# A change to a kernel

A Trainium2 kernel in Tile. Each change is traced through the code before it is run; then its result is given, and at the end why.

## The inputs

From the reference program:

~~~python
D_MODEL = 1024
BATCH = 1
SEQ = 512
DEPTH = 1
LN_EPS = 1e-5
RMS_EPS = 1e-6
GLA_HEADS = 4
GLA_DK = D_MODEL // 2
GLA_DV = D_MODEL
GLA_HK = GLA_DK // GLA_HEADS
GLA_HV = GLA_DV // GLA_HEADS
GLA_GATE_RANK = 16
GLA_TAU = 16.0
GLA_CHUNK = 64
MLA_HEADS = 8
MLA_Q_RANK = 384
MLA_KV_RANK = 256
MLA_NOPE = 128
MLA_ROPE = 64
MLA_V = 128
MLA_QK = MLA_NOPE + MLA_ROPE
ROPE_THETA = 10000.0
Q_BLOCK = 128
D_FF = 4 * D_MODEL
N_BRANCH = 2
DEEPNORM_ALPHA = (2.0 * DEPTH) ** 0.25
DEEPNORM_BETA = (8.0 * DEPTH) ** -0.25
IN_SPLITS = (GLA_DK, GLA_DK, GLA_DV, GLA_DV, GLA_GATE_RANK, MLA_Q_RANK, MLA_KV_RANK + MLA_ROPE, N_BRANCH * D_MODEL)
D_IN = sum(IN_SPLITS)
kernel_name = 'hybrid_gla_mla_deepnorm_block'
~~~

The reference program's inputs, by name, type and shape:

~~~text
x: float32 [1, 512, 1024]
positions: int32 [1, 512]
ln_in_g: float32 [1024]
ln_in_b: float32 [1024]
w_in: float32 [1, 1024, 5840]
w_gla_a2: float32 [1, 16, 512]
b_gla_a2: float32 [1, 512]
gla_norm_g: float32 [1, 1024]
w_o_gla: float32 [1, 1024, 1024]
q_a_norm_g: float32 [1, 384]
w_q_b: float32 [1, 384, 1536]
kv_a_norm_g: float32 [1, 256]
w_kv_b: float32 [1, 256, 2048]
w_o_mla: float32 [1, 1024, 1024]
b_gate: float32 [1, 2048]
w_out: float32 [1, 1024, 1024]
ln1_g: float32 [1, 1024]
ln1_b: float32 [1, 1024]
w_ff1: float32 [1, 1024, 4096]
w_ff2: float32 [1, 4096, 1024]
ln2_g: float32 [1, 1024]
ln2_b: float32 [1, 1024]
~~~

## The kernel

This version passes the check below. Parts that the changes do not touch are left out, as marked.

~~~python
import math
from contextlib import ExitStack
import numpy as np
import concourse.bass as bass
import concourse.tile as tile
from concourse import mybir
from concourse._compat import with_exitstack
F32 = mybir.dt.float32
F32R = mybir.dt.float32r
BF = mybir.dt.bfloat16
I32 = mybir.dt.int32
U8 = mybir.dt.uint8
AF = mybir.ActivationFunctionType
ALU = mybir.AluOpType
AX = mybir.AxisListType
P = 128
T = 512
D = 1024
NT = T // P
NK = D // P
LN_EPS = 1e-5
RMS_EPS = 1e-6
GH = 4
HV = 256
MH = 8
QR = 384
KVR = 256
NOPE = 128
ROPE = 64
HQ = NOPE + ROPE
DFF = 4 * D
ALPHA = 2.0 ** 0.25
C_Q, C_K, C_V, C_R, C_A, C_G = 0, 512, 1024, 2048, 3072, 3792
LAT = 720
LQ = 16
LKV = 400
LKR = 656
MAGIC = 12582912.0
# ... lines 39 to 41 left out
PI_F = float(np.nextafter(np.float32(math.pi), np.float32(0.0)))
LEVELS = (1, 2, 4, 8, 16, 32, 64)
PACK_A = P + 2 * NK
PACK_B = 3 + 2 + NK + GH + 2 * NK + 2 * NK + P + 32
@with_exitstack
def tile_hybrid_block(ctx: ExitStack, tc: tile.TileContext, I, out, dbg=None):
    nc = tc.nc
    dbg = dbg or {}
    consts = ctx.enter_context(tc.tile_pool(name="consts", bufs=1))
    pa = ctx.enter_context(tc.tile_pool(name="pa", bufs=32))
    pb = ctx.enter_context(tc.tile_pool(name="pb", bufs=22))
    sm = ctx.enter_context(tc.tile_pool(name="sm", bufs=4))
    pm = ctx.enter_context(tc.tile_pool(name="pm", bufs=4, space=bass.MemoryType.PSUM))
    px = ctx.enter_context(tc.tile_pool(name="px", bufs=4, space=bass.MemoryType.PSUM))
    uid = [0]
    def nm(s):
        uid[0] += 1
        return f"{s}_{uid[0]}"
    TAG_C = ('h0', 'qn', 'PT1', 'res', 'bc', 'T1', 'T2')
    TAG_W = {'wraw': 3, 'whi': 2, 'wlo': 2}
    def A(shape, dt=F32, n="a"):
        tag, bufs = ("C", 8) if n in TAG_C else (n, TAG_W[n]) if n in TAG_W else ("A", 24)
        return pa.tile(shape, dt, tag=tag, bufs=bufs, name=nm(n))
    def B(shape, dt=F32, n="b"):
        return pb.tile(shape, dt, tag="B", name=nm(n))
    def S(shape, dt=F32, n="s"):
        return sm.tile(shape, dt, tag=n, name=nm(n))
    def MM(n="mm"):
        return pm.tile([P, T], F32, tag="mm", name=nm(n))
    def PX(shape=(P, T), dt=F32, n="px"):
        return px.tile(list(shape), dt, tag="px", name=nm(n))
    def f(ap):
        return ap.bitcast(F32)
    act = nc.scalar.activation
    vtt = nc.vector.tensor_tensor
    vts = nc.vector.tensor_scalar
    stt = nc.vector.scalar_tensor_tensor
    gtt = nc.gpsimd.tensor_tensor
    mm = nc.tensor.matmul
    def bcast_row(name):
        t = A([P, D], F32, "bc")
        src = I[name]
        nc.scalar.dma_start(t, bass.AP(tensor=src.tensor, offset=src.offset, ap=[[0, P], [1, D]]))
        return t
    def split(src, hi, lo, scale=None):
        if scale is None:
            act(hi, src, AF.Copy)
            return vtt(lo, src, f(hi), op=ALU.subtract)
        else:
            act(hi, src, AF.Copy, scale=scale)
            return stt(lo, src, scale, f(hi), op0=ALU.mult, op1=ALU.subtract)
    ca = consts.tile([P, PACK_A], F32, name="ca")
    nc.scalar.dma_start(ca, I["c_pack_a"])
    xt = []
    def load_x(*tts):
        for tt in tts:
            t = A([P, D], F32, "x")
            for c in (slice(0, T), slice(T, D)) if tt < 2 else (slice(0, D),):
                nc.sync.dma_start(t[:, c], I["x"][tt * P:(tt + 1) * P, c])
            xt.append(t)
    load_x(0, 1)
    ident = ca[:, 0:P]
    g_in = ca[:, P:P + NK]
    b_in = ca[:, P + NK:P + 2 * NK]
    mhalf = consts.tile([P, 8], F32, name="mhalf")
    nc.vector.memset(mhalf, -0.5)
    identr = consts.tile([P, P], F32R, name="identr")
    ones = consts.tile([P, P], F32R, name="ones")
    cmask = consts.tile([P, T], F32, name="cmask")
    stream = []
    st = {"dma": 0, "spl": 0, "gates": ()}
    DMA_AHEAD, SPLIT_AHEAD = 2, 1
    def plan(name, c0, n, k_lo=0, k_hi=None, heads=None, res=False, per=2):
        w = I[name]
        K = w.shape[0] // P
        k_hi = K if k_hi is None else k_hi
        idx = []
        for k0 in range(k_lo, k_hi, per):
            nk = min(per, k_hi - k0)
            if heads is None:
                src = w.rearrange("(k p) n -> p k n", p=P)
                dmas = [(slice(0, nk), src[:, k0:k0 + nk, c0:c0 + n], None)]
            else:
                hw, h0, nh = heads
                src = w.rearrange("(k p) (h c) -> p k h c", p=P, c=hw)
                cw = n // nh
                dmas = [(kk, src[:, k0 + kk, h0:h0 + nh, c0:c0 + cw], cw) for kk in range(nk)]
            idx.append(len(stream))
            stream.append({"dmas": dmas, "nk": nk, "n": n, "res": res})
        return {"idx": idx, "nk": k_hi - k_lo, "per": per}
    def pump(i):
        while st["dma"] < min(len(stream), i + 1 + DMA_AHEAD):
            e = stream[st["dma"]]
            st["dma"] += 1
            if "src" in e:
                continue
            raw = A([P, e["nk"], T * 2 // e["nk"]], F32, "wraw")
            for sl, src, cw in e["dmas"]:
                dst = raw[:, sl, :e["n"]]
                if cw is not None:
                    dst = dst.rearrange("p (h c) -> p h c", c=cw)
                nc.sync.dma_start(dst, src)
            e["raw"] = raw
        while st["spl"] < min(len(stream), i + 2 + SPLIT_AHEAD):
            e = stream[st["spl"]]
            if st["spl"] > i + e.get("ahead", SPLIT_AHEAD) and not e["res"]:
                break
            nk, n = e["nk"], e["n"]
            hi, lo = [A([P, nk, T * 2 // nk], F32R, w) for w in HOME["a" if e["res"] else e.get("home", "w")]]
            raw = e["src"]() if "src" in e else e.pop("raw")
            with ExitStack() as gates:
                for g in st["gates"]:
                    gates.enter_context(tc.issue_after(g.ins))
                st["ins"] = act(hi[:, :nk, :n], raw[:, :nk, :n], AF.Copy)
                vtt(lo[:, :nk, :n], raw[:, :nk, :n], f(hi[:, :nk, :n]), op=ALU.subtract)
            st["gates"] = ()
            e["w"] = (hi, lo)
            st["spl"] += 1
    def weights(pl, k):
        per = pl["per"]
        i = pl["idx"][k // per]
        pump(i)
        hi, lo = stream[i]["w"]
        return hi[:, k % per, :], lo[:, k % per, :]
    active = []
    def spawn(g):
        active.append(g)
        return g
    def step(g):
        try:
            next(g)
        except StopIteration:
            active.remove(g)
    WID = [2]
    def tick(width):
        for g in list(active[:width or WID[0]]):
            step(g)
    def finish(*gs):
        while any(g in active for g in gs):
            for g in list(active):
                if g in gs:
                    step(g)
    def part(x, i, c):
        return x[i][:, c] if isinstance(x, tuple) else x[:, i, c]
    def gemm_fm(pl, xs, n, evac, width=None, toks=slice(0, T), accs=None, guard=None):
        na = n // P
        accs = accs or [MM() for _ in range(na)]
        for k in range(pl["nk"]):
            hi, lo = weights(pl, k)
            xh, xl = part(xs[k], 0, toks), part(xs[k], 1, toks)
            first, last = k == 0, k == pl["nk"] - 1
            for a in range(na):
                c = slice(a * P, (a + 1) * P)
                o = accs[a][:, toks]
                mm(o, hi[:, c], xh, start=first, stop=False)
                mm(o, hi[:, c], xl, start=False, stop=False)
                mm(o, lo[:, c], xh, start=False, stop=last)
            if not last:
                tick(width)
        if guard:
            guard()
        if evac is not None:
            for a in range(na):
                evac(a, accs[a])
                if a == na // 2 - 1:
                    pump(pl["idx"][-1] + 1)
        tick(width)
        return accs
    def gemm_tm(pls, xs, n, evac, width=None, tts=range(NT), guard=None, ks=None, accs=None, new=None, fine=False):
        accs = {} if accs is None else accs
        share = n <= 256 and len(pls) == 1 and len(tts) == NT
        nk = pls[0]["nk"]
        for k in ks or range(nk):
            ws = [weights(pl, k) for pl in pls]
            first, last = k == 0, k == nk - 1
            for tt in tts:
                c = slice(tt * P, (tt + 1) * P)
                xh, xl = xs[k][:, 0, c], xs[k][:, 1, c]
                for j, (hi, lo) in enumerate(ws):
                    if first:
                        if share and tt % 2:
                            accs[tt, j] = accs[tt - 1, j][:, 256:]
                        else:
                            accs[tt, j] = (new or MM)()
                    o = accs[tt, j][:, :n]
                    opens = first and not (share and tt % 2)
                    mm(o, xh, hi[:, :n], start=opens, stop=False, skip_group_check=share)
                    mm(o, xh, lo[:, :n], start=False, stop=False, skip_group_check=share)
                    mm(o, xl, hi[:, :n], start=False, stop=last, skip_group_check=share)
                if fine:
                    tick(width)
            if not last and not fine:
                tick(width)
        if evac is None:
            return accs
        if guard:
            guard()
        todo = [(tt, j) for tt in tts for j in range(len(pls))]
        for i, (tt, j) in enumerate(todo):
            evac(tt, j, accs[tt, j])
            if i == len(todo) // 2 - 1:
                pump(pls[-1]["idx"][-1] + 1)
        tick(width)
    half = LAT // 2
    PL = {}
    for i in range(2):
        PL["lat", i] = plan("w_in", C_A + i * half, half, res=True)
    PL["q"] = plan("w_in", C_Q, T)
    PL["k"] = plan("w_in", C_K, T)
    ORDER = (("r", 0), ("v", 0), ("g", 0), ("v", 1), ("g", 2), ("qr", 0), ("g", 1), ("g", 3), ("qr", 1))
    RPH = ("T1", "11", "22", "T2", "21", "T3", "T4")
    RW = {}
    RAHEAD, RHOME = 2, "wawawawawawaww"
    def plan_qr(g):
        PL["qr", g] = plan("w_q_b", NOPE, 4 * ROPE, heads=(HQ, 4 * g, 4), per=4)
    for sec, i in ORDER:
        if sec == "v":
            PL["v", i] = plan("w_in", C_V + i * T, T)
        elif sec == "r":
            for n, op in enumerate(RPH):
                for hf in range(2):
                    PL["r", n, hf] = len(stream)
                    if op in ("11", "21"):
                        plan("w_in", C_R, T, 4 * (op == "21") + 2 * hf, 4 * (op == "21") + 2 * hf + 2)
                    else:
                        stream.append({"src": lambda q=(op, hf): RW[q], "nk": 2, "n": T, "res": False})
                    stream[-1].update(ahead=RAHEAD, home=RHOME[2 * n + hf])
        elif sec == "g":
            PL["g", i // 2, i % 2] = plan("w_in", C_G + i * T, T)
        else:
            plan_qr(i)
    def plan_pair(pr):
        PL["qn", pr] = plan("w_q_b", 0, 2 * P, heads=(HQ, 2 * pr, 2))
        PL["kn", pr] = plan("w_kv_b", 0, 2 * P, heads=(2 * P, 2 * pr, 2))
        PL["mv", pr] = plan("w_kv_b", P, 2 * P, heads=(2 * P, 2 * pr, 2))
    PL["yg", 0] = plan("w_o_gla", 0, T)
    plan_pair(0)
    PL["yg", 1] = plan("w_o_gla", T, T)
    plan_pair(1)
    plan_pair(2)
    plan_pair(3)
    for mb in range(2):
        PL["ym", mb] = plan("w_o_mla", mb * T, T)
    def plan_zip(key, specs):
        pls = [{"idx": [], "nk": 8, "per": 2} for _ in specs]
        for k0 in range(0, 8, 2):
            for j, (name, c0, kb, res) in enumerate(specs):
                pls[j]["idx"] += plan(name, c0, T, kb + k0, kb + k0 + 2, res=res)["idx"]
        PL[key] = pls
    plan_zip("out", [("w_out", 0, 0, True), ("w_out", T, 0, True)])
    FC = 4
    F1 = [((0, 4), (4, 2), (6, 2))] + [tuple((b, 2) for b in range(0, 8, 2))] * 3
    HOMES = "wwrawarawawawa"
    HOME = {"w": ("whi", "wlo"), "r": ("wraw", "wraw"), "a": ("xh", "xl")}
    WIN = (("11", 0, 0), ("21", 0, 1), ("11", 1, 0), ("21", 1, 1), ("T1", 0, 2), ("T1", 1, 2), ("T2", 0, 3), ("T2", 1, 3),
           ("T4", 0, 4), ("T4", 1, 4), ("22", 0, 5), ("22", 1, 5), ("T3", 0, 6), ("T3", 1, 6))
    def win_items(ci):
        return WIN if ci < FC - 1 else WIN[:8] + WIN[10:12] + WIN[8:10] + WIN[12:]
    fb = 0
    for ci in range(FC):
        nb = 8
        for b, w in F1[ci]:
            PL["f1", ci, b] = plan("w_ff1", (fb + b) * P, w * P, res=(ci == 0 and b == 0), per=8 // w)
        PL["f2", ci] = []
        for n, (op, hf, _) in enumerate(win_items(ci)):
            PL["f2", ci].append(len(stream))
            stream.append({"src": lambda q=(ci, op, hf): WQ[q], "nk": 2, "n": T, "res": False,
                           "ahead": 2, "home": "r" if ci == FC - 1 and n == 12 else HOMES[n]})
        fb += nb
    def ln_rows(src, dst, mv, on_act=False):
        bst = S([P, 2, 6], F32, "bst")
        for j in range(2):
            with ExitStack() as after:
                if j and "nmr" in st:
                    after.enter_context(tc.issue_after(st.pop("nmr").ins))
                nc.vector.bn_stats(bst[:, j, :], src[:, j * T:(j + 1) * T])
        nc.vector.bn_aggr(mv, bst)
        vts(mv[:, 1:2], mv[:, 1:2], LN_EPS, None, op0=ALU.add)
        st["pow"] = gtt(mv[:, 1:2], mv[:, 1:2], mhalf[:, 0:1], op=ALU.pow)
        if on_act:
            nmr = S([P, 1], F32, "nmr")
            st["nmr"] = stt(nmr, mv[:, 0:1], -1.0, mv[:, 1:2], op0=ALU.mult, op1=ALU.mult)
            act(dst, src, AF.Identity, scale=mv[:, 1:2], bias=nmr)
        else:
            vts(dst, src, mv[:, 0:1], mv[:, 1:2], op0=ALU.subtract, op1=ALU.mult)
    def ln_transpose(rows, g, b, outs, hf, alt=False, n="h0"):
        tk = slice(hf * 256, (hf + 1) * 256)
        for k in range(NK):
            if len(outs) <= k:
                outs.append(A([P, 2, T], F32R, n) if n == "h0" else (B([P, T], F32R, n), B([P, T], F32R, n)))
            p = MM() if alt and k in (4, 5) else PX()
            for i in range(2):
                nc.tensor.transpose(p[:, i * P:(i + 1) * P], rows[2 * hf + i][:, k * P:(k + 1) * P], ident)
            tmp = B([P, 256], F32, "lnt")
            hi, lo = part(outs[k], 0, tk), part(outs[k], 1, tk)
            ha = act(hi, p[:, :256], AF.Identity, scale=g[:, k:k + 1], bias=b[:, k:k + 1])
            if k % 2 and (alt or n == "h1"):
                act(tmp, p[:, :256], AF.Identity, scale=g[:, k:k + 1], bias=b[:, k:k + 1])
            else:
                vts(tmp, p[:, :256], g[:, k:k + 1], b[:, k:k + 1], op0=ALU.mult, op1=ALU.add)
            hd = (gtt if alt and k % 2 else vtt)(lo, tmp, f(hi), op=ALU.subtract)
            if n == "h1":
                st["ln"] = (ha, hd)
            yield hd
    mvin = consts.tile([P, NT, 2], F32, name="mvin")
    hT = []
    def ln_in0():
        for tt in range(2):
            ln_rows(xt[tt], xt[tt], mvin[:, tt, :], on_act=tt == 0)
        yield from ln_transpose(xt, g_in, b_in, hT, 0, alt=True)
    pump(-1)
    last_in = list(ln_in0())[4]
    act(identr, ident, AF.Copy)
    act(ones, ident, AF.Identity, scale=0.0, bias=1.0)
    cb = consts.tile([P, PACK_B], F32, name="cb")
    nc.scalar.dma_start(cb, I["c_pack_b"])
    cut = np.cumsum([0, 3, 2, NK, GH, 2 * NK, NK, NK, P, 32]).tolist()
    qag, kvg, glg, bga, bgt, ln1g, ln1b, neg, invf = [cb[:, cut[i]:cut[i + 1]] for i in range(9)]
    posi = consts.tile([P, NT], I32, name="posi")
    nc.scalar.dma_start(posi, I["positions"].rearrange("(t p) -> p t", p=P))
    nl = len(LEVELS)
    lmask = cmask.bitcast(U8)[:, :nl * 256].rearrange("p (l o u i) -> p l o u i", l=nl, o=2, u=2)
    lmi = A([P, 2, len(LEVELS), 64], I32, "lmi")
    nc.scalar.dma_start(lmi[:, 0], I["c_lmask"])
    wa2 = B([80, T], F32, "wa2")
    nc.gpsimd.memset(wa2, 0.0)
    for i in range(3):
        nc.scalar.dma_start(wa2[32 * i:32 * i + 16, :], I["w_gla_a2"])
    hbg = consts.tile([P, 2 * NK], F32, name="hbg")
    cs2 = consts.tile([P, NT, ROPE], F32, name="cs2")
    sn2 = consts.tile([P, NT, ROPE], F32, name="sn2")
    def prep():
        with tc.issue_after(st["pow"].ins):
            nc.gpsimd.memset(lmi[:, 1], 0)
        for li, s in enumerate(LEVELS):
            nc.gpsimd.dma_start(lmi[s:, 1, li], I["c_lmask"][:P - s, li])
        with tc.issue_after(last_in.ins):
            vts(hbg, bgt, 0.5, None, op0=ALU.mult)
        posf = consts.tile([P, NT], F32, name="posf")
        with tc.issue_after(last_in.ins):
            nc.vector.tensor_copy(posf, posi)
        ang = B([P, NT, 32], F32, "ang")
        for tt in range(NT):
            vts(ang[:, tt, :], invf, posf[:, tt:tt + 1], None, op0=ALU.mult)
        yield
        angs = []
        for sh in (0.0, 0.25):
            kq = B([P, NT, 32], F32, "kq")
            vts(kq, ang, 1.0 / (2.0 * math.pi), sh, op0=ALU.mult, op1=ALU.add)
            vts(kq, kq, MAGIC, None, op0=ALU.add)
            vts(kq, kq, MAGIC, None, op0=ALU.subtract)
            r = B([P, NT, 32], F32, "rr")
            stt(r, kq, -TWO_PI_1, ang, op0=ALU.mult, op1=ALU.add)
            stt(r, kq, -TWO_PI_2, r, op0=ALU.mult, op1=ALU.add)
            stt(r, kq, -TWO_PI_3, r, op0=ALU.mult, op1=ALU.add)
            vts(r, r, sh * 2.0 * math.pi, PI_F, op0=ALU.add, op1=ALU.min)
            vts(r, r, -PI_F, None, op0=ALU.max)
            angs.append(r)
            yield
        act(sn2[:, :, 32:], angs[0], AF.Sin)
        act(cs2[:, :, :32], angs[1], AF.Sin)
        nc.vector.tensor_copy(cs2[:, :, 32:], cs2[:, :, :32])
        vts(sn2[:, :, :32], sn2[:, :, 32:], -1.0, None, op0=ALU.mult)
        yield
    def rope(src, cs, sn, dst, tmp, tmp2):
        vtt(tmp, src, cs, op=ALU.mult)
        vtt(tmp2[..., 0:32], src[..., 32:64], sn[..., 0:32], op=ALU.mult)
        vtt(tmp2[..., 32:64], src[..., 0:32], sn[..., 32:64], op=ALU.mult)
        gtt(dst, tmp, tmp2, op=ALU.add)
    lat = [None] * NT
    def ev_lat(i):
        def e(a, j, ps):
            if lat[a] is None:
                lat[a] = A([P, LAT], F32, "lat")
            if (a + i) % 2 == 0:
                nc.vector.tensor_copy(lat[a][:, i * half:(i + 1) * half], ps[:, :half])
            else:
                act(lat[a][:, i * half:(i + 1) * half], ps[:, :half], AF.Copy)
        return e
    QK = [None] * GH
    def ev_q(a, ps):
        QK[a] = A([P, 2, T], F32, "qk")
        act(QK[a][:, 1, :], ps, AF.Copy, scale=P ** -0.5)
    def ev_k(a, ps):
        nc.vector.tensor_copy(QK[a][:, 0, :], ps)
    qlT, ckT, GL, KKs = [], [], [], []
    aT = B([80, T], F32R, "aT")
    wa = B([80, T], F32R, "wa")
    def rms_T(c0, n, g, outs):
        ss = S([P, NT], F32, "ss")
        for tt in range(NT):
            j = B([P, T], F32, "sqj")
            with tc.issue_after(st["ins"].ins):
                act(j[:, :n], lat[tt][:, c0:c0 + n], AF.Square, accum_out=ss[:, tt:tt + 1])
        vts(ss, ss, 1.0 / n, RMS_EPS, op0=ALU.mult, op1=ALU.add)
        rs = S([P, NT], F32, "rs")
        gtt(rs, ss, mhalf[:, :NT], op=ALU.pow)
        yield
        for tt in range(NT):
            vts(lat[tt][:, c0:c0 + n], lat[tt][:, c0:c0 + n], rs[:, tt:tt + 1], None, op0=ALU.mult)
        yield
        for k in range(n // P):
            p = PX()
            for tt in range(NT):
                nc.tensor.transpose(p[:, tt * P:(tt + 1) * P], lat[tt][:, c0 + k * P:c0 + (k + 1) * P], ident)
            yield
            o = A([P, 2, T], F32R, "latT")
            split(p, o[:, 0, :], o[:, 1, :], scale=g[:, k:k + 1])
            outs.append(o)
    t_ln = [None]
    def latents():
        p = PX()
        for tt in range(NT):
            nc.tensor.transpose(p[:16, tt * P:(tt + 1) * P], lat[tt][:, 0:16], ident)
        act(wa, wa2, AF.Copy)
        vtt(wa[64:80], wa2[64:80], f(wa[64:80]), op=ALU.subtract)
        act(aT, wa2, AF.Copy, scale=0.0)
        yield
        for i in (0, 2):
            act(aT[32 * i:32 * i + 16], p[:16, :], AF.Copy)
        at = B([16, T], F32, "at")
        vtt(at, p[:16, :], f(aT[0:16]), op=ALU.subtract)
        nc.vector.tensor_copy(aT[32:48], at)
        yield
        azs = []
        for h in range(GH):
            z = PX()
            mm(z, wa[:, h * P:(h + 1) * P], aT, start=True, stop=True)
            az = B([P, T], F32, "az")
            last = act(az, z, AF.Abs, bias=bga[:, h:h + 1])
            g = B([P, T], F32, "g")
            vts(g, z, bga[:, h:h + 1], 0.0, op0=ALU.add, op1=ALU.min)
            azs.append(az)
            GL.append(g)
            if h % 2 == 1:
                yield
        with tc.issue_after(last.ins):
            for h in range(GH):
                last = act(azs[h], azs[h], AF.Exp, scale=-1.0)
        yield
        with tc.issue_after(last.ins):
            for h in range(GH):
                last = act(azs[h], azs[h], AF.Ln, bias=1.0)
        t_ln[0] = last
        for h in range(GH):
            gtt(GL[h], GL[h], azs[h], op=ALU.subtract)
        yield
    def latents2():
        yield from rms_T(LQ, QR, qag, qlT)
        yield from rms_T(LKV, KVR, kvg, ckT)
        kr = B([P, NT, ROPE], F32, "kr")
        kt1 = B([P, NT, ROPE], F32, "kt1")
        kt2 = B([P, NT, ROPE], F32, "kt2")
        for tt in range(NT):
            rope(lat[tt][:, LKR:LKR + ROPE], cs2[:, tt, :], sn2[:, tt, :], kr[:, tt, :], kt1[:, tt, :], kt2[:, tt, :])
        yield
        krh = B([P, NT, 2, ROPE], F32R, "krh")
        krl = B([P, NT, 2, ROPE], F32R, "krl")
        nc.gpsimd.memset(f(krl[:, :, 1, :]), 0.0)
        for i in range(2):
            act(krh[:, :, i, :], kr, AF.Copy)
        vtt(krl[:, :, 0, :], kr, f(krh[:, :, 0, :]), op=ALU.subtract)
        yield
        KK = A([P, 2, T], F32R, "KK")
        p = PX(dt=F32R)
        for tt in range(NT):
            nc.tensor.transpose(p[:, tt * P:(tt + 1) * P], krh[:, tt].rearrange("p a b -> p (a b)"), identr)
        act(KK[:, 0, :], f(p), AF.Copy)
        p = PX(dt=F32R)
        for tt in range(NT):
            nc.tensor.transpose(p[:, tt * P:(tt + 1) * P], krl[:, tt].rearrange("p a b -> p (a b)"), identr)
        yield
        act(KK[:, 1, :], f(p), AF.Copy)
        KKs.append(KK)
    def lr(t2, s):
        v = t2[:, 0, :]
        return bass.AP(tensor=v.tensor, offset=v.offset, ap=[v.ap[0], [2 * s, T // (2 * s)], [T + s, 2], [1, s]])
    def pairs(v, s):
        return v.rearrange("p (n two s) -> p n two s", two=2, s=s)
    Vp = [None] * 2
    Rp = [None] * 2
    ogT = [None] * NK
    def proj_v(hp, guard=None):
        vp = []
        def e(a, j, ps):
            if a % 2 == 0:
                vp.append((A([P, 2, T], F32R, "vh"), A([P, 2, T], F32R, "vl")))
            split(ps, vp[-1][0][:, a % 2, :], vp[-1][1][:, a % 2, :])
            if a == NT - 1:
                Vp[hp] = vp
        gemm_tm([PL["v", hp]], hT, T, e, guard=guard)
    RS = {}
    def r_load(op, i, j, hf, add=False):
        w = I["w_in"].rearrange("(k p) n -> p k n", p=P)
        if not add:
            RW[op, hf] = A([P, 2, T], F32, "rw")
        k0 = 4 * i + 2 * hf
        nc.gpsimd.dma_start(RW[op, hf], w[:, k0:k0 + 2, C_R + j * T:C_R + (j + 1) * T], **({"accum_op": ALU.add} if add else {}))
    def r_add(dst, src, i, j):
        for hf in range(2):
            RW[dst, hf] = RW[src, hf]
            r_load(dst, i, j, hf, add=True)
    def r_sums():
        H, L = slice(0, 256), slice(256, T)
        def pair(n):
            return [A([P, 4, 256], F32R, n) for _ in range(2)]
        X = [B([P, 2, 256], F32, "sx") for _ in range(2)]
        RS["S1"], RS["S4"] = pair("s1"), pair("s4")
        for m in range(2):
            c = slice(2 * m, 2 * m + 2)
            x = X[m]
            for kk in range(2):
                k = 2 * m + kk
                t = B([P, 2, 256], F32, "st")
                vtt(t, f(hT[k + 4][:, :, L]), f(hT[k][:, :, L]), op=ALU.subtract)
                vtt(x[:, kk], t[:, 0], t[:, 1], op=ALU.add)
                yield
            split(x, RS["S1"][0][:, c], RS["S1"][1][:, c])
            yield
            for kk in range(2):
                k = 2 * m + kk
                for w in range(2):
                    vtt(x[:, kk], x[:, kk], f(hT[k][:, w, H]), op=ALU.add)
            yield
            y = B([P, 2, 256], F32, "sy")
            for kk in range(2):
                k = 2 * m + kk
                vtt(y[:, kk], x[:, kk], f(hT[k + 4][:, 0, H]), op=ALU.subtract)
                vtt(y[:, kk], y[:, kk], f(hT[k + 4][:, 1, H]), op=ALU.subtract)
            yield
            split(y, RS["S4"][0][:, c], RS["S4"][1][:, c])
            yield
        RS["S2"] = pair("s2")
        for m in range(2):
            c = slice(2 * m, 2 * m + 2)
            split(X[m], RS["S2"][0][:, c], RS["S2"][1][:, c], scale=-1.0)
            yield
        RS["S3"] = pair("s3")
        for m in range(2):
            c = slice(2 * m, 2 * m + 2)
            y = B([P, 2, 256], F32, "sy")
            for kk in range(2):
                k = 2 * m + kk
                t = B([P, 2, 256], F32, "st")
                vtt(t, f(hT[k][:, :, H]), f(hT[k][:, :, L]), op=ALU.subtract)
                vtt(y[:, kk], t[:, 0], t[:, 1], op=ALU.add)
            yield
            split(y, RS["S3"][0][:, c], RS["S3"][1][:, c])
            yield
    def proj_r():
        a, b = [MM() for _ in range(2)], None
        b = [MM() for _ in range(2)]
        R = {}
        def put(key, t, o, scale=1.0):
            if key not in R:
                R[key] = A([P, 2, T], F32, "rg")
            act(R[key][:, t], o, AF.Copy, scale=scale)
        def last(key, t, o, op):
            r = R[key][:, t]
            vtt(r, r, o, op=op)
            th = B([P, T], F32, "th")
            act(th, r, AF.Tanh, scale=0.5)
            stt(r, th, 1.0, r, op0=ALU.add, op1=ALU.mult)
        def lhs(n, k, t):
            c = slice(t * P, (t + 1) * P)
            d = slice(256 + t * P, 256 + (t + 1) * P)
            if n in (1, 4):
                h = hT[k + 4 * (n == 4)]
                return h[:, 0, c], h[:, 1, c]
            if n == 6:
                return hT[k + 4][:, 0, d], hT[k + 4][:, 1, d]
            key = {0: "S1", 2: "S4", 3: "S2", 5: "S3"}[n]
            while key not in RS:
                step(t_rs)
            return [w[:, k, c] for w in RS[key]]
        for n in range(7):
            o = a if n in (1, 3, 5) else b
            for hf in range(2):
                pump(PL["r", n, hf])
                for pp in range(2):
                    for t in range(2):
                        xh, xl = lhs(n, 2 * hf + pp, t)
                        hi, lo = [w[:, pp] for w in stream[PL["r", n, hf]]["w"]]
                        opens = n in (0, 1, 4, 6) and hf == 0 and pp == 0
                        mm(o[t], xh, hi, start=opens, stop=False, skip_group_check=True)
                        mm(o[t], xh, lo, start=False, stop=False, skip_group_check=True)
                        mm(o[t], xl, hi, start=False, stop=hf == 1 and pp == 1, skip_group_check=True)
                if hf == 0 or n == 6:
                    tick(None)
                if n == 0 and hf == 1:
                    r_add("T2", "T1", 1, 1)
                if n == 2 and hf == 1:
                    r_add("T3", "22", 0, 1)
                if n == 3 and hf == 1:
                    r_add("T4", "T2", 1, 0)
            for t in range(2):
                if n == 0:
                    put("22", t, o[t], -1.0)
                elif n == 1:
                    put("11", t, o[t])
                elif n == 2:
                    put("12", t, o[t], -1.0)
                elif n == 3:
                    last("12", t, o[t], ALU.subtract)
                elif n == 4:
                    last("11", t, o[t], ALU.add)
                elif n == 5:
                    put("21", t, o[t])
                    last("22", t, o[t], ALU.subtract)
                else:
                    last("21", t, o[t], ALU.add)
            if n < 6:
                tick(None)
        Rp[0], Rp[1] = [R["11"], R["21"]], [R["12"], R["22"]]
    SS = [None] * GH
    QKP = [None] * GH
    TOT = [None] * GH
    def totals(h):
        t = TOT[h] = B([P, T], F32, "tot")
        src, o, n = GL[h], 0, T // 2
        while n >= 4:
            a = src.rearrange("p (n two) -> p n two", two=2)
            src = t[:, o:o + n]
            gtt(src, a[:, :, 0], a[:, :, 1], op=ALU.add)
            o += n
            n //= 2
        act(GL[h], GL[h], AF.Exp, scale=1.0 / 16.0)
        act(t[:, :o], t[:, :o], AF.Exp, scale=1.0 / 16.0)
    def products(h, qk):
        pr = B([P, T], F32, "pr")
        gtt(pr, qk[:, 0, :], qk[:, 1, :], op=ALU.mult)
        QKP[h] = [B([P, T], F32R, "qkp") for _ in range(2)]
        act(QKP[h][0], pr, AF.Copy)
        gtt(QKP[h][1], pr, f(QKP[h][0]), op=ALU.subtract)
    def gla_levels(h):
        qk = QK[h]
        QK[h] = None
        SD = B([P, NT, P], F32, "SD")
        s128 = kq = None
        def view(t, off, side, blk, step, s):
            return bass.AP(tensor=t.tensor, offset=t.offset + off, ap=[t.ap[0], [side, 2], [blk, T // (2 * s)], [step, s]])
        def grow(s):
            new = view(qk[:, 0, :], 0, T + s, 2 * s, 1, s)
            tot, o = (GL[h], 0) if s == 1 else (TOT[h], T - 2 * T // s)
            vtt(new, new, view(tot, o + 1, -1, 2, 0, s), op=ALU.mult)
        def half_lr(t2, s, i):
            v = t2[:, 0, :]
            return bass.AP(tensor=v.tensor, offset=v.offset + 2 * i * P,
                           ap=[v.ap[0], [2 * s, P // s], [T + s, 2], [1, s]])
        def packed(M, s, i):
            v = M[:, i, 0, :]
            return bass.AP(tensor=v.tensor, offset=v.offset,
                           ap=[v.ap[0], [2 * s, P // s], [s + (-2 * P if i else 2 * P), 2], [1, s]])
        def taken(v, s, step):
            return bass.AP(tensor=v.tensor, offset=v.offset + s, ap=[v.ap[0], [step, 2], [2 * s, P // s], [1, s]])
        def pack(s):
            M = B([P, 2, 2, P], F32, "M")
            for i in range(2):
                act(packed(M, s, i), half_lr(qk, s, i), AF.Copy)
            return M
        def take(s, p):
            nonlocal s128, kq
            if s <= 64:
                mk = lmask[:, LEVELS.index(s)].rearrange("p o u (n s) -> p o (u n) s", s=s)
                nc.vector.copy_predicated(taken(SD[:, 0, :], s, 2 * P - s), mk, taken(p[:, :2 * P], s, -s))
            elif s == 128:
                s128 = B([P, 2, 2, P], F32R, "s128")
                split(p[:, :256].rearrange("p (a b) -> p a b", b=P), s128[:, 0], s128[:, 1])
            else:
                split(p[:, :256], kq[:, 0, 0], kq[:, 0, 1])
        if h == 0:
            totals(0)
            products(0, qk)
        vtt(qk[:, 1, :], qk[:, 1, :], GL[h], op=ALU.mult)
        s = 1
        M = pack(1)
        yield
        diag = PX()
        for w in range(2):
            mm(diag, ones, QKP[h][w], start=w == 0, stop=w == 1)
        prev = None
        while s < T:
            if s == 2:
                vtt(SD, diag.rearrange("p (t i) -> p t i", i=P), ident[:, None, :].to_broadcast([P, NT, P]), op=ALU.mult)
            if s == 16 and h + 1 < GH:
                totals(h + 1)
                products(h + 1, QK[h + 1])
            p = PX()
            if s <= 64:
                for u in range(2):
                    mm(p[:, u * P:(u + 1) * P], M[:, 0, u, :], M[:, 1, u, :], start=True, stop=True)
            elif s == 128:
                for i in range(2):
                    mm(p[:, i * P:(i + 1) * P], qk[:, 0, 2 * i * P:(2 * i + 1) * P],
                       qk[:, 1, (2 * i + 1) * P:(2 * i + 2) * P], start=True, stop=True)
            else:
                for j in range(2):
                    nc.tensor.transpose(p[:, j * P:(j + 1) * P], qk[:, 0, j * P:(j + 1) * P], ident)
                kq = A([P, 2, 2, 256], F32R, "kq")
                split(qk[:, 1, 256:], kq[:, 1, 0], kq[:, 1, 1])
            if prev is not None:
                take(*prev)
            prev = (s, p)
            if s < 256:
                grow(s)
            s *= 2
            if s <= 64:
                M = pack(s)
# ... lines 750 to 767 left out
        def V(j):
            c = slice(h % 2 * HV, (h % 2 + 1) * HV)
            return [t[:, j % 2, c] for t in Vp[h // 2][j // 2]]
# ... lines 771 to 819 left out
    STAG = 3
    QS = [None] * MH
    scale = HQ ** -0.5
    def mla_qr(g):
        qst = []
        def ev_qr(a, j, ps):
            src = ps[:, :4 * ROPE].rearrange("p (h c) -> p h c", c=ROPE)
            csb = cs2[:, a, None, :].to_broadcast([P, 4, ROPE])
            snb = sn2[:, a, None, :].to_broadcast([P, 4, ROPE])
            t1 = B([P, 4, ROPE], F32, "rt1")
            t2 = B([P, 4, ROPE], F32, "rt2")
            rope(src, csb, snb, t1, t1, t2)
            q2 = B([P, 4, 2, ROPE], F32R, "q2")
            split(t1, q2[:, :, 0, :], q2[:, :, 1, :], scale=scale)
            qst.append(q2)
        gemm_tm([PL["qr", g]], qlT, 4 * ROPE, ev_qr)
        def tr():
            for h in range(4):
                p = PX(dt=F32R)
                for tt in range(NT):
                    nc.tensor.transpose(p[:, tt * P:(tt + 1) * P], qst[tt][:, h].rearrange("p a b -> p (a b)"), identr)
                yield
                q = B([P, T], F32R, "QS")
                act(q, f(p), AF.Copy)
                QS[4 * g + h] = q
# ... lines 845 to 849 left out
        def ev_v(a, j, ps):
            t = B([P, 2, 256], F32R, "mv")
            split(ps[:, :256], t[:, 0, :], t[:, 1, :])
            vt[a] = t
        def ev_n(dst, sc):
            def e(a, ps):
                dst[a] = A([P, 2, T], F32R, "qn")
                split(ps, dst[a][:, 0, :], dst[a][:, 1, :], scale=sc)
            return e
# ... lines 859 to 862 left out
    def mla_head(h, hl, qn, kn, vt):
        for _ in range((0 if h == MH - 1 else STAG) * hl):
# ... lines 865 to 890 left out
        PT = [A([P, 2, T], F32R, "PT0"), A([P, 2, T], F32R, "PT1"), B([P, 2, 256], F32R, "PT2")]
# ... lines 892 to 923 left out
    def ln_in1():
        for i in range(4):
            if i == 0:
                load_x(2)
            if i == 2:
                load_x(3)
            yield
        with tc.issue_after(last_in.ins):
            for tt in (2, 3):
                ln_rows(xt[tt], xt[tt], mvin[:, tt, :])
        yield
        yield from ln_transpose(xt, g_in, b_in, hT, 1, alt=False)
# ... lines 936 to 955 left out
    def lane_levels():
        for o in range(2):
            with tc.issue_after(last_in.ins):
                nc.vector.tensor_copy(lmask[:, :, o], lmi[:, o, :, None, :].to_broadcast([P, len(LEVELS), 2, 64]))
        for h in range(GH):
            yield from gla_levels(h)
            lv[h] = True
    def lane_out():
        for h in range(GH):
            yield from gla_out(h)
    t_lv, t_out = spawn(lane_levels()), spawn(lane_out())
    def levels_upto(h):
        while not lv[h]:
            step(t_lv)
# ... lines 970 to 972 left out
    def gates(br, mb):
        def ev_g(a, ps):
            m = mb * 4 + a
            if gt[m] is None:
                gt[m] = A([P, 2, T], F32, "gt")
            act(gt[m][:, br, :], ps, AF.Tanh, scale=0.5, bias=hbg[:, br * NK + m:br * NK + m + 1])
        gemm_fm(PL["g", br, mb], hT, T, ev_g)
    for sec, i in ORDER:
        if sec == "v":
            proj_v(i)
# ... lines 983 to 990 left out
    def y_gla(mb):
        def ev_y(a, ps):
            g = gt[mb * 4 + a]
            stt(g[:, 0, :], g[:, 0, :], 1.0, ps, op0=ALU.add, op1=ALU.mult)
        gemm_fm(PL["yg", mb], ogT, T, ev_y)
    mT = []
    def y_mla(mb, guard=None):
        def ev_y2(a, ps):
            g = gt[mb * 4 + a]
            stt(g[:, 1, :], g[:, 1, :], 1.0, ps, op0=ALU.add, op1=ALU.mult)
            vtt(g[:, 0, :], g[:, 0, :], g[:, 1, :], op=ALU.add)
            m = A([P, 2, T], F32R, "mT")
            st["om"] = split(g[:, 0, :], m[:, 0, :], m[:, 1, :], scale=0.5)
            mT.append(m)
        gemm_fm(PL["ym", mb], omT_lazy, T, ev_y2, guard=guard)
    class Lazy:
        def __getitem__(self, h):
            while omT[h] is None:
                tick(2)
            return omT[h]
# ... lines 1011 to 1047 left out
    def ev_res(a, j, ps):
        vtt(res[a][:, j * T:(j + 1) * T], ps, res[a][:, j * T:(j + 1) * T], op=ALU.add)
    acc01 = {}
    t_res = spawn(residual())
    def out_early():
        gemm_tm(PL["out"], mT, T, None, tts=(0, 1), ks=range(4), accs=acc01, new=PX)
    y_mla(1, out_early)
    h1T = []
    def ln1(hf):
        for tt in (2 * hf, 2 * hf + 1):
            mv = S([P, 2], F32, "mv")
            ln_rows(res[tt], res[tt], mv)
        yield
        for k, _ in enumerate(ln_transpose(res, ln1g, ln1b, h1T, hf, n="h1")):
            if k % 2:
                yield
# ... lines 1064 to 1086 left out
    def ln2_stats(tt, j, w=T, c0=0):
        if LN2[tt] is None:
            LN2[tt] = (B([P, 4 if tt == 3 else 2, 6], F32, "bst"), S([P, 2], F32, "mv"))
        c = j * T + c0
        i = 2 * j + c0 // w if tt == 3 else j
        nc.vector.bn_stats(LN2[tt][0][:, i, :], res[tt][:, c:c + w])
# ... lines 1093 to 1116 left out
    def win_load(ci):
        w2 = I["w_ff2"].rearrange("(k p) n -> p k n", p=P)
        for op, i, j in (("12", 0, 1), ("11", 0, 0), ("22", 1, 1), ("21", 1, 0)):
            for hf in range(2):
                t = A([P, 2, T], F32, "wq")
                k0 = 8 * ci + 4 * hf + i
                nc.gpsimd.dma_start(t, w2[:, k0:k0 + 3:2, j * T:(j + 1) * T])
                WQ[ci, op, hf] = t
    def win_sums(ci):
        def held(*a, **kw):
            with ExitStack() as gates:
                if "ev" in st:
                    gates.enter_context(tc.issue_after(st["ev"].ins))
                vtt(*a, **kw)
# ... lines 1131 to 1141 left out
    def win_hid(R, ops):
        a11, a12, a21, a22 = R[:, 0, :256], R[:, 1, :256], R[:, 0, 256:], R[:, 1, 256:]
        X = A([P, 4, 256], F32, "hx")
# ... lines 1145 to 1208 left out
        def tile_product(ns, t, c0=0, w=T, new=None):
            for n in ns:
                for pp in range(2):
                    o = product(n, pp, t, slice(c0, c0 + w), new)
                    tick(4)
            return o
# ... lines 1215 to 1254 left out
    WQ, WT = {}, {}
    for ci in range(FC):
# ... lines 1257 to 1260 left out
        def ev_h(a, ps):
# ... lines 1262 to 1266 left out
            R = ops["R"]
# ... lines 1268 to 1287 left out
_FLAT = {
# ... lines 1289 to 1294 left out
    def cols(name):
        return np.asarray(inputs[name]).reshape(-1, P).T
# ... lines 1297 to 1311 left out
def kernel(**inputs):
# ... lines 1313 to 1317 left out
    for name, a in _host(inputs).items():
        arrays[f"in_{name}_dram"] = a
        aps[name] = nc.dram_tensor(f"in_{name}_dram", a.shape, mybir.dt.from_np(a.dtype), kind="ExternalInput").ap()
    o = nc.dram_tensor("out_0_dram", (T, D), F32, kind="ExternalOutput").ap()
# ... lines 1322 to 1326 left out
~~~

## The check

Each version is built for the chip and then run in the instruction-level simulator with its race detector on. The run must end, and the outputs must be finite and agree with the reference within bounds. A version can fail by a data race, a semaphore race, a deadlock, NaN or inf, wrong values, a read of memory that it has not written, or a refusal by the build. The simulator fills memory that was never written with NaN and refuses most reads of bytes that still belong to an earlier tile. Tile gives a tile its slot at its first write; tiles of one tag take their slots in the order in which the code first writes them, while other ready work may be reordered; a deadlock over slots is found when the kernel is built. The race detector takes semaphore waits and drains, with what follows from them, as order. Queue order serves between TensorE's matmuls and transposes, except in the row-tile case below; on another engine it does not order a compute instruction's write after an earlier compute instruction's read, whatever the distance. It also counts as data races, when nothing orders them, two engines on one PSUM bank and 32-partition quadrant, reads included; two matmuls from different row tiles of one tiling mode into one bank and quadrant; and two Pool instructions in which different Q7 cores both read or both write the same 16 partitions, the cores being counted from each operand's start partition. A wait on an engine's compute instruction covers its earlier compute instructions. Most reads of SBUF or PSUM bytes last written under another tensor's name are refused, padding included.

## Change 1, to the kernel above

~~~diff
--- before.py
+++ after.py
@@ -248,7 +248,7 @@
         PL["lat", i] = plan("w_in", C_A + i * half, half, res=True)
     PL["q"] = plan("w_in", C_Q, T)
     PL["k"] = plan("w_in", C_K, T)
-    ORDER = (("r", 0), ("v", 0), ("g", 0), ("v", 1), ("g", 2), ("qr", 0), ("g", 1), ("g", 3), ("qr", 1))
+    ORDER = (("v", 0), ("r", 0), ("g", 0), ("v", 1), ("g", 2), ("qr", 0), ("g", 1), ("g", 3), ("qr", 1))
     RPH = ("T1", "11", "22", "T2", "21", "T3", "T4")
     RW = {}
     RAHEAD, RHOME = 2, "wawawawawawaww"
~~~

### Trace

1. The diff has one hunk. `ORDER` now begins `("v", 0), ("r", 0)` instead of `("r", 0), ("v", 0)`. The list is read twice. The planning loop builds `stream`, so the four `v0` entries now precede the fourteen `r` entries. The execution loop `for sec, i in ORDER` issues `proj_v(0)` before the `r` section. The change touches tags "whi", "wlo", "wraw", "A" (24 slots) and "mm" (4 PSUM slots). Shapes and indices are unaltered.

2. Do stream indices still match use? `PL["r", n, hf] = len(stream)` and `plan` both record positions as they append, and execution follows the same list. The numbering stays consistent, so `weights` and `pump` advance monotonically. This closes on `PL["r", n, hf] = len(stream)`.

3. Can `RW[q]` be looked up too early? Entries r0 and r1 are `T1`. Formerly they were split during the last entries of `k`; now they are split during the last entries of `v0`, which is later. `T2` sits at r6 and r7, and `r_add("T2", ...)` runs at n=0, hf=1, when `pump` has reached at most r3. `T3` and `T4` (r10 to r13) are made at n=2 and n=3, when `pump` has reached at most r7 and r9. These lookups close. The initial loads of `T1` and `22` are in lines left out.

4. Weight homes: at i=v0[2], `st["spl"] > i + e.get("ahead", ...)` admits r0 (i+2), home "w". Its slot is that of v0[2], whose matmuls are emitted just after. Those matmuls do not depend on r0, so the split merely waits. At i=v0[3], r1 is admitted with home "a", taking two "A" slots ("xh", "xl"). r1's readers are in `proj_r`, at n=0, hf=1.

5. PSUM: `gemm_tm` for `v0` has n=512, so `share` is false and it takes four `MM()` tiles, all four slots. `proj_r` takes four more: `a` two and `b` two. Those of `b` are written first, at n=0. They need `v0` accumulators released, and these are released only by `split(ps, vp[-1][0]..., vp[-1][1]...)`, which writes "vh" and "vl". Those names are in neither `TAG_C` nor `TAG_W`, so they are four tiles of tag "A".

6. Question: are four "A" slots free when `v0` is evacuated? Tiles whose last readers come later:
 - `latT`: 384/128 + 256/128 = 5, read by the MLA projections.
 - `KK`: 1.
 - `QK`: up to 4, each held until its head's levels end.
 - `rw`: 2 for `T1`, 2 for `22` if already loaded. `r_add` reuses the same tiles, so they stay live into n=5 and n=6.
 - r1's pair: 2.
 - `S1` and `S4`: 4, read at n=0 and n=2.
 
 The sum is 18; the four V tiles make 22. `S2` makes 24, `S3` 26. A live `kq` adds one.

7. How far has `r_sums` gone? It allocates `S1` and `S4` in its first step but fills them at steps 3, 6, 9 and 12. `while key not in RS` checks only the key. For n=0, hf=1 to read a written `S1` in the passing order, step 9 must be issued by then, with one tick after hf=0. About eight steps were therefore done before `proj_r`. `v0` adds seven ticks before its evacuation, and `tick` steps the first three lanes. If `t_rs` is among them, about step 15 is reached: `S2` is written (13, 14) and `S3` is next. If it had been complete before, all eight S tiles are held.

8. Corrected count: with `S2` only, 5+1+4+4+2+6+4 = 26, not the 24 of step 6, since r1's pair and all of `rw` and `QK` are included: S1/S4 alone gives 24. It exceeds 24 once `S2` is written, unless two `QK` tiles have been released. Formerly V was written after `proj_r`, when the S tiles and `rw` were dead and the four `rg` tiles were added.

9. Could anything release a slot? The S tiles, `rw` and r1's pair are released by `r` matmuls and splits, which need "mm" slots held by `v0`. `v0`'s accumulators need V tiles. A `QK` tile goes only when its levels end, and those write `kq`, also tag "A", placed after V if not yet issued. `latT` waits for `qr` and later sections. The circle has no exit once the tag is full.

10. A second place: the output lane could meet `Vp[0]` set while `Rp` is still `[None] * 2`. `gla_out` is partly left out, so this is not decided.

11. Races: V tiles, S tiles and matmuls remain dependencies that Tile tracks; `first` still opens each accumulator, and values are algebraically unchanged.

12. Weighing: the likeliest first fault is the slot circle between tag "A" (V behind the S and `rw` tiles) and the four "mm" banks, found while building. It depends on lane progress in unseen lines. The missing `Rp` is second. A pass would rest on an early release of `QK` tiles. The forecast is a deadlock.

Verdict before the run: it deadlocks (chance of passing: 30 in 100).

### Result

The version deadlocked.

~~~text
DeadlockException: Deadlock detected!
Tile vh_244_1280 (needed by I-1282, InstActivation from kernel.py::88) is waiting for a slot of tag 'A' of pool 'pa' (bufs=24); all of that tag's slots are held by KK_223_1159, latT_166_887, latT_173_917, latT_175_939, latT_201_1037, latT_209_1082, qk_141_774, qk_142_776, qk_146_784, qk_147_786, rw_102_573, rw_103_575, rw_149_791, rw_150_793, s1_111_605, s1_112_606, s2_171_913, s2_172_914, s3_185_972, s3_186_973, s4_113_607, s4_114_608, xh_240_1244, xl_241_1245.
Tile mm_254_1305 (needed by I-1307, InstMatmult from kernel.py::626) is waiting for a slot of tag 'mm' of pool 'pm' (bufs=4); all of that tag's slots are held by mm_194_1014, mm_195_1018, mm_196_1022, mm_197_1026.
Tile whi_264_1356 (needed by I-1358, InstActivation from kernel.py::155) is waiting for a slot of tag 'whi' of pool 'pa' (bufs=2); all of that tag's slots are held by whi_230_1183, whi_247_1288.
Tile wraw_317_1644 (needed by I-1645, InstDMACopy from kernel.py::143) is waiting for a slot of tag 'wraw' of pool 'pa' (bufs=3); all of that tag's slots are held by wraw_257_1324, wraw_281_1453, wraw_286_1480.
If the tiles on a line above must be live at the same time, raise bufs= for their tag or give some of them another tag.
  line 1322, in kernel: with _tile.TileContext(nc, schedule_with_timeline_sim=True) as tc:
~~~

## Trying a fix

Step 9's circle: all 24 "A" slots are held, `s3_185`, `s3_186` and `xh_240` among them, so `vh_244` waits, while `mm_194` to `mm_197` keep `mm_254` waiting. V needs a buffer outside "A" until `proj_r` ends; two "wraw" tiles serve, and late publication also covers step 10.

~~~diff
--- before.py
+++ after.py
@@ -521,8 +521,14 @@
     Vp = [None] * 2
     Rp = [None] * 2
+    VR = []
     ogT = [None] * NK
     def proj_v(hp, guard=None):
         vp = []
         def e(a, j, ps):
+            if hp == 0:
+                if a % 2 == 0:
+                    VR.append(A([P, 2, T], F32, "wraw"))
+                act(VR[-1][:, a % 2, :], ps, AF.Copy)
+                return
             if a % 2 == 0:
                 vp.append((A([P, 2, T], F32R, "vh"), A([P, 2, T], F32R, "vl")))
@@ -654,4 +660,11 @@
                 tick(None)
         Rp[0], Rp[1] = [R["11"], R["21"]], [R["12"], R["22"]]
+        vp = []
+        for v in VR:
+            vh, vl = A([P, 2, T], F32R, "vh"), A([P, 2, T], F32R, "vl")
+            for i in range(2):
+                split(v[:, i, :], vh[:, i, :], vl[:, i, :])
+            vp.append((vh, vl))
+        Vp[0] = vp
     SS = [None] * GH
     QKP = [None] * GH
~~~

The copies into "wraw" release the four "mm" banks without an "A" slot, and the values are split unchanged once `r` is done. One "wraw" slot remains for the weights of `11`, `21` and the next gate, which suffices one at a time. During `proj_r` tag "A" peaks at 24 even with one `kq`, if left-out lines take no more. Earlier head levels could also crowd tag "B". A pass is more likely than not. Chance of passing: 66 in 100.

The patched version passed the check.

The pass confirms that V's evacuation closed the circle; the patched version was not run on a chip. It cures the fault: `v0`'s matmuls still precede `r`, and its accumulators now leave PSUM without an "A" slot. It gives up the early split of V, and weight loads share one "wraw" slot meanwhile. That late publication "covers step 10" was a guess at left-out lines of `gla_out`; no run tested it alone. The try's count, "peaks at 24 even with one `kq`", is false: the message lists 24 held tiles with no `kq` among them, so a `kq` wanted at that point would be the twenty-fifth and would have to wait for a slot. That such a wait ends is shown only by the pass, since lines of `gla_levels` are left out.

## Why change 1 failed

The rule comes from the message: a tile waits while all slots of its tag are held. When no slot is free, a section must therefore not evacuate PSUM into slots whose release needs a later section that itself waits for the PSUM slots the first section holds. Before the change, `r` came first, so the S tiles and `rw` were spent before V was written in "A", and `proj_r` had its accumulators before `v0` took the "mm" slots.

On a chip. The build stops while the instructions are being ordered, so no program exists and nothing reaches a chip.

The trace in hindsight. The forecast of a deadlock was right, and by the true cause: step 5 tied "mm" to V's evacuation, and steps 6 to 9 closed the circle.

Step 6 is false at "The sum is 18; the four V tiles make 22. `S2` makes 24, `S3` 26": its own items give 20, then 24, 26 and 28. Step 8 corrects the second and the third. Step 6 is also one phase late where it keeps the `rw` tiles live "into n=5 and n=6": `pump` issues the last splits that read them, of `T3` in n=4 and of `T4` in n=5. All four are live at `v0`'s evacuation either way.

Step 7, a guess, says "About eight steps were therefore done": `s3_185` is numbered before `mm_194`, so `r_sums` had likely entered its fifteenth step before `v0`'s accumulators were named. Its alternative, all eight S tiles held, is what happened.

Step 9 rests partly on left-out lines of `gla_levels`; the message shows all four `qk` held. Step 10's `Rp` doubt stays open: the build stopped on the slots, and the patched version sets `Rp` before `Vp[0]`.

To carry over. When sections that share slot tags are reordered, add up what is live in each tag at the moved section's evacuation, and check that its output slots do not depend on a later section that needs the PSUM slots it still holds.
